# A change to a kernel

A Trainium2 kernel in raw Bass. Each change is traced through the code before it is run; then its result is given, and at the end why.

## The inputs

From the reference program:

~~~python
D_MODEL = 1024
BATCH = 1
SEQ = 512
DEPTH = 2
F32 = jnp.float32
N_BRANCH = 4
ROPE_THETA = 500000.0
NORM_EPS = 1e-6
Q_BLOCK = 128
NEG_INF = -1e30
GDN_HEADS = 4
GDN_DK = 64
GDN_DV = 64
GDN_CONV = 4
GDN_CHUNK = 64
MLA_HEADS = 4
MLA_Q_LORA = 256
MLA_KV_LORA = 128
MLA_NOPE = 64
MLA_ROPE = 32
MLA_DV = 64
RWKV_HEADS = 4
RWKV_DH = 64
RWKV_DECAY_LORA = 64
RWKV_AAA_LORA = 64
RWKV_GATE_LORA = 128
RWKV_GN_EPS = 64e-5
DSA_HEADS = 4
DSA_DH = 64
IDX_HEADS = 8
IDX_DH = 64
IDX_TOPK_MAX = 256
D_FF = 4 * D_MODEL
GDN_QKV = 2 * GDN_HEADS * GDN_DK + GDN_HEADS * GDN_DV
GDN_SPLITS = (GDN_QKV, GDN_HEADS, GDN_HEADS, GDN_HEADS * GDN_DV)
MLA_SPLITS = (MLA_Q_LORA, MLA_KV_LORA, MLA_ROPE)
RWKV_W = RWKV_HEADS * RWKV_DH
RWKV_SPLITS = (RWKV_W, RWKV_W, RWKV_W, RWKV_DECAY_LORA, RWKV_AAA_LORA, RWKV_GATE_LORA)
DSA_W = DSA_HEADS * DSA_DH
DSA_SPLITS = (IDX_HEADS * IDX_DH, IDX_DH, IDX_HEADS, DSA_W, DSA_W, DSA_W)
GATE_SPLITS = (D_MODEL,) * N_BRANCH
~~~

The reference program's inputs, by name, type and shape:

~~~text
x: float32 [1, 512, 1024]
positions: int32 [1, 512]
mix_norm_g: float32 [2, 1024]
w_in: float32 [2, 1024, 7920]
gdn_conv_w: float32 [2, 4, 768]
gdn_a_log: float32 [2, 4]
gdn_dt_bias: float32 [2, 4]
gdn_norm_g: float32 [2, 64]
mla_q_norm_g: float32 [2, 256]
mla_kv_norm_g: float32 [2, 128]
mla_w_uq: float32 [2, 256, 384]
mla_w_ukv: float32 [2, 128, 512]
rwkv_mu: float32 [2, 1024]
rwkv_w0: float32 [2, 256]
rwkv_w_w2: float32 [2, 64, 256]
rwkv_a0: float32 [2, 256]
rwkv_w_a2: float32 [2, 64, 256]
rwkv_w_g2: float32 [2, 128, 256]
rwkv_k_k: float32 [2, 256]
rwkv_k_a: float32 [2, 256]
rwkv_r_k: float32 [2, 4, 64]
rwkv_ln_w: float32 [2, 256]
rwkv_ln_b: float32 [2, 256]
w_out_gdn: float32 [2, 256, 1024]
w_out_mla: float32 [2, 256, 1024]
w_out_rwkv: float32 [2, 256, 1024]
w_out_dsa: float32 [2, 256, 1024]
w_o: float32 [2, 1024, 1024]
mlp_norm_g: float32 [2, 1024]
w_up: float32 [2, 1024, 4096]
w_down: float32 [2, 4096, 1024]
final_norm_g: float32 [1024]
~~~

## The kernel

This version passes the check below. Parts that the changes do not touch are left out, as marked.

~~~python
from contextlib import ExitStack
import numpy as np
import concourse.bass as bass
from concourse import mybir
ALU = mybir.AluOpType
ACT = mybir.ActivationFunctionType
F32 = mybir.dt.float32
F32R = mybir.dt.float32r
I32 = mybir.dt.int32
AX_X = mybir.AxisListType.X
P = 128
T = 512
# ... lines 13 to 15 left out
TT = T // P
C = 64
# ... lines 18 to 34 left out
OUT_RING = 6
SPLIT = 2
# ... lines 37 to 54 left out
UNITS = unit_list()
NU = len(UNITS)
# ... lines 57 to 105 left out
    at, cols = 0, []
# ... lines 107 to 122 left out
def build(nc, x_in, pos_in, wstream, par_in, const_in, tabs, x_dram, out):
    ctx = ExitStack()
    with ctx:
        def sb(name, shape, dt=F32):
            return ctx.enter_context(nc.sbuf_tensor(name, shape, dt))
        def sem(name):
            return ctx.enter_context(nc.semaphore(name))
        h_hi = sb("h_hi", [P, KT, T], F32R)
# ... lines 131 to 142 stand in the diff
        un_z = sb("un_z", [P, 2, 4 * C])
        pc = sb("pc", [P, 2, NC])
        ab = sb("ab", [P, TT, 16])
        gsm = sb("gsm", [P, 6, M])
        m8 = sb("m8", [P, 8])
        sml = sb("sml", [P, 16])
        att = sb("att", [P, 3, 4])
        AQ = 45
        with nc.sbuf_tensor("arena", [P, AQ * T], F32) as arena:
            pass
        parts = sb("parts", [P, 4, KT, T], F32R)
        def ar(q, shape, at=0):
            n = int(np.prod(shape))
            v = arena[:, q * T + at:q * T + at + n]
            if len(shape) == 1:
                return v
            names = " ".join("abcd"[:len(shape)])
            return v.rearrange(f"p ({names}) -> p {names}", **{k: s for k, s in zip("abcd", shape)})
        xT = ar(AQ - KT, (KT, T))
        def cst(name):
            a, w = CONST[name]
            return consts[:, a:a + w]
# ... lines 165 to 170 left out
        S, per, before, key = {}, {}, {}, {}
# ... lines 172 to 184 left out
        out_here = [sem(f"out_here{i}") for i in range(OUT_RING)]
# ... lines 186 to 199 left out
        for name, n in (
# ... lines 201 to 213 left out
            ("g_sq2", 1), ("g_gv", 2), ("g_gr", 1), ("g_gs", 1), ("g_out", 1),
            ("misc_in", 2), ("ab_in", 1),
            ("d_in", 8), ("d_vf", 2), ("d_v", 2), ("d_ik", 2), ("d_rot", 8), ("d_sc", 24), ("d_acc", 24), ("d_bias", 4),
            ("d_ss", 16), ("d_p", 16), ("d_pn", 16), ("d_pt", 16), ("d_o", 16), ("d_kz", 2),
            ("m_in", 2), ("m_sq", 1), ("m_nv", 2), ("m_rec", 1), ("m_rs", 1), ("m_c", 1), ("m_q", 4), ("m_k", 4), ("m_v", 2),
# ... lines 219 to 224 stand in the diff
        def at(l, name, k):
            return l * per[key[name]] + before[name] + k
# ... lines 227 to 253 left out
        def merges_to(g):
            return sum(UNITS[i % NU][0] == "merge" for i in range(g))
        block = ctx.enter_context(nc.Block())
        R = dict(
            rw=ar(0, (4, T + 1)), rm=ar(9, (8, T)), sw=ar(5, (2, T)), cs=ar(7, (2, T)), a=ar(35, (2, T)), g=ar(29, (2, T)),
            p=ar(17, (2, T)), pi=ar(19, (2, T)), pe=ar(21, (2, T)), kk=ar(23, (2, T)), tmp=ar(25, (2, T)),
            rt=ar(27, (2, T)), et=ar(0, (2, T)), bd=ar(31, (2, T)), kd=ar(33, (2, T)),
            bh=ar(39, (2, T)), kh=ar(41, (2, T)), bon=ar(43, (2, T)),
            e_tok=ar(17, (TT, 256)), b_tok=ar(19, (TT, 256)), k_tok=ar(21, (TT, 256)), v_tokz=ar(23, (TT, 2, 256)),
# ... lines 263 to 266 left out
        G = dict(
# ... lines 268 to 271 left out
            e_tok=ar(15, (TT, 256)), v_tok=ar(19, (TT, 256)), b_tok=ar(17, (TT, 256)),
            x=ar(25, (M, C)), y=ar(27, (M, C)), t=ar(29, (M, C)),
            wt=ar(0, (2, T)), up=ar(4, (TT, 256)), o=ar(7, (2, T)), sq2=ar(9, (2, T)),
            g_wide=ar(41, (M * C,)), b_wide=ar(43, (M * C,)),
        )
        conv_out = lambda c: mg[:, (c + 6) % 8, :]
# ... lines 278 to 288 stand in the diff
        xout = ar(0, (TT, D))
# ... lines 290 to 292 left out
        relu = ar(32, (2, T))
        relu2 = ar(34, (2, T))
# ... lines 295 to 302 left out
        def _(sp):
# ... lines 304 to 309 left out
            for g in range(L * NU):
# ... lines 311 to 314 left out
                if UNITS[u][0] == "merge":
                    n = merges_to(g)
                    if n >= OUT_RING:
                        sp.wait_ge(S["mg_done"], n - OUT_RING + 1)
                    sp.dma_start(out_ring[:, n % OUT_RING, :, :], wstream[g, :, KT * P:].rearrange("p (k n) -> p k n", n=P)).then_inc(out_here[n % OUT_RING], 16)
# ... lines 320 to 329 left out
            for half in range(2):
                cols = slice(half * D // 2, (half + 1) * D // 2)
                sp.wait_ge(S["o_tok"], TT * (half + 1))
# ... lines 333 to 335 left out
        def _(pool):
            pool.dma_start(par[:], par_in[0]).then_inc(par_here, 16)
            for g in range(L * NU):
                l, u = divmod(g, NU)
                pool.wait_ge(S["split_hi"], g + 1)
                for half in range(2):
                    ks = slice(4 * half, 4 * half + 4)
# ... lines 343 to 354 stand in the diff
                if UNITS[u] == ("merge", 3, 2):
                    pool.wait_ge(S["d_o"], at(l, "d_o", 16))
                    pool.dma_start(Mv["tab"], tabs[1].rearrange("k p t -> p k t")).then_inc(tab_m_here, 16)
                if UNITS[u] == ("up", 2) and l + 1 < L:
# ... lines 359 to 361 left out
        def _(pe):
            mm = nc.tensor.matmul
# ... lines 364 to 371 left out
            def split_product(g, b, hi, lo, sem_name=None, k0=0):
# ... lines 373 to 382 left out
            def feat_group(want, l, hi, lo, pool, done, sem_name=None, k0=0):
# ... lines 384 to 386 left out
                split_product(g, b, hi, lo, sem_name, k0).then_inc(a_full if pool == "a" else v_full, 1)
            def mean_square(l):
# ... lines 389 to 391 left out
                mm(b[:], cst("ones"), sums[1], start=True, stop=True).then_inc(v_full, 1)
# ... lines 393 to 405 left out
            def gates(l, br, i):
                numbers = []
                for j in range(2):
                    g = begin_unit(("merge", br, 2 * i + j), l)
                    numbers.append(merges_to(g))
                    b, reader, emptied = banks.next("a", "mg_sig")
# ... lines 412 to 430 stand in the diff
                    g = begin_unit(("merge", br, 2 * i + j), l)
                    numbers.append(merges_to(g))
# ... lines 433 to 515 left out
            def scan(l, x, V, fill):
                pe.wait_ge(S[x + "_s0"], at(l, x + "_s0", 1))
                pe.wait_ge(S[x + "_wt"], at(l, x + "_wt", 2))
                for c in range(NC):
                    t, par_ = divmod(c, 2)
                    rows = slice(par_ * C, (par_ + 1) * C)
# ... lines 522 to 556 left out
            def attention(l, x, q_of, k_of, v, fill):
                steps = [(qt, h) for qt in range(TT) for h in range(H)]
                for i in range(len(steps) + 3):
                    if i < len(steps):
                        qt, h = steps[i]
                        b, reader, emptied = banks.next("v", x + "_ss")
                        pe.wait_ge(reader, emptied)
                        mm(b[:, 0:(qt + 1) * P], q_of(h, qt), k_of(h, (qt + 1) * P), start=True, stop=True).then_inc(v_full, 1)
                    if 2 <= i < len(steps) + 2:
                        j = i - 2
                        qt, h = steps[j]
                        b, reader, emptied = banks.next("a", x + "_pt")
                        pe.wait_ge(reader, emptied)
                        pe.wait_ge(S[x + "_pn"], at(l, x + "_pn", j + 1))
                        for k in range(qt + 1):
                            ins = nc.tensor.transpose(b[:, k * P:(k + 1) * P], V_ss(x)[:, j % 4, k * P:(k + 1) * P], cst("ident"))
                        ins.then_inc(a_full, 1)
                    if i >= 3:
                        j = i - 3
                        qt, h = steps[j]
                        b, reader, emptied = banks.next("v", x + "_o")
                        pe.wait_ge(reader, emptied)
                        pe.wait_ge(S[x + "_pt"], at(l, x + "_pt", j + 1))
                        rows = slice((h % 2) * C, (h % 2 + 1) * C)
                        for k in range(qt + 1):
                            ins = mm(b[rows, 0:P], v[:, k, h * C:(h + 1) * C], V_pt(x)[:, j % 2, k, :],
                                     start=k == 0, stop=k == qt)
                        ins.then_inc(v_full, 1)
                    fill(i)
# ... lines 586 to 597 left out
            for l in range(L):
# ... lines 599 to 609 left out
                def low_rank(weights, act_tile):
                    for f in range(2):
                        b, reader, emptied = banks.next("a", "r_lora")
                        pe.wait_ge(reader, emptied)
                        mm(b[:], weights[:, f * P:(f + 1) * P], act_tile, start=True, stop=True).then_inc(a_full, 1)
# ... lines 615 to 651 left out
                block_sums(l, "r_sq2", 1, R["sq"], 2, "r_gv")
# ... lines 653 to 661 stand in the diff
                        b, reader, emptied = banks.next("a", "g_feat")
                        pe.wait_ge(reader, emptied)
                        for t in range(TT):
                            m = t * H + 2 * f
                            wide = G["g_wide" if src == "g" else "b_wide"][:, m * C:(m + 2) * C]
                            ins = mm(b[:, t * P:(t + 1) * P], wide, cst(rhs), start=True, stop=True)
                        ins.then_inc(a_full, 1)
                b, reader, emptied = banks.next("v", "g_gc")
                pe.wait_ge(reader, emptied)
# ... lines 671 to 678 stand in the diff
                pair_matrices(G["co"][:, 2:4, :], G["co"][:, 0:2, :], "g")
# ... lines 680 to 689 left out
                for i in range(10):
# ... lines 691 to 696 left out
                    if i == 1:
                        for nm in ("dup", "dup_rot"):
                            b, reader, emptied = banks.next("v", "d_ik")
                            pe.wait_ge(reader, emptied)
                            mm(b[:], cst(nm), misc[:, 1, :], start=True, stop=True).then_inc(v_full, 1)
                    if 2 <= i:
                        j = i - 2
                        src = Dv["iq"][:, j, :] if j < 4 else Dv["q"][:, j - 4, :] if j < 6 else Dv["k"][:, j - 6, :]
                        b, reader, emptied = banks.next("v", "d_rot")
                        pe.wait_ge(reader, emptied)
# ... lines 707 to 712 stand in the diff
                    for t2 in range(2):
                        for f in range(2):
                            t = 2 * half + t2
                            ins = nc.tensor.transpose(b[:, t2 * 256 + f * P:t2 * 256 + (f + 1) * P], Dv["vf"][:, f, t * P:(t + 1) * P], cst("ident"))
                    ins.then_inc(a_full, 1)
# ... lines 718 to 728 stand in the diff
                pe.wait_ge(S["d_kz"], at(l, "d_kz", 2))
# ... lines 730 to 738 stand in the diff
                for k in range(2):
                    ins = mm(b[:], cst("ones"), Mv["sq"][:, k, :], start=k == 0, stop=k == 1)
                ins.then_inc(v_full, 1)
# ... lines 742 to 748 stand in the diff
                    pe.wait_ge(reader, emptied)
                    for k in range(2):
                        ins = mm(b[0:96, :], pr("uq")[:, k * 384 + h * 96:k * 384 + (h + 1) * 96], Mv["cq"][:, k, :], start=k == 0, stop=k == 1)
                    ins.then_inc(a_full, 1)
                for h in range(H):
                    b, reader, emptied = banks.next("a", "m_k")
                    pe.wait_ge(reader, emptied)
                    mm(b[0:64, :], pr("ukv")[:, h * P:h * P + C], misc[:, 0, :], start=True, stop=True).then_inc(a_full, 1)
# ... lines 757 to 766 left out
                mm(b[0:96, :], cst("rot_m")[64:96, 0:96], misc[64:96, 1, :], start=True, stop=True).then_inc(v_full, 1)
                for h in range(H):
                    b, reader, emptied = banks.next("v", "m_rot")
# ... lines 770 to 776 stand in the diff
                pe.wait_ge(S["m_v"], at(l, "m_v", 2))
                numbers = []
                pieces = gate_pieces(l, 1, 0, numbers)
# ... lines 780 to 790 stand in the diff
                    else:
                        feat_group(("wo", i), l, mg_hi, mg_lo, "v", "wo_done")
                for q in range(QUARTERS + 1):
# ... lines 794 to 800 left out
                    if q >= 1:
                        for i in range(8):
                            hi, lo = up_hi[(q - 1) % 2], up_lo[(q - 1) % 2]
# ... lines 804 to 818 left out
        def _(act):
# ... lines 820 to 824 left out
            def invert(l, x, V, fill):
                for half in range(2):
                    act.wait_ge(a_full, filled.next())
                    b = filled.bank()
                    act_fn(V["t"][:, half * M // 2:(half + 1) * M // 2, :], bank_m(b), ACT.Copy).then_inc(S[x + "_ti"], 1)
                for n in range(len(LEVELS)):
                    fill(n)
            def tok(l, x, V, names):
                for nm in names:
                    for half in range(2):
                        act.wait_ge(a_full, filled.next())
                        b = filled.bank()
                        if nm == "v_tokz":
                            for p in range(2):
                                rows = slice(p * C, (p + 1) * C)
# ... lines 840 to 844 left out
            def after_inverse(l, x, V):
                for p_ in range(2):
# ... lines 847 to 849 left out
                    act_fn(wt[:, :, p_, :], bank_m(b), ACT.Copy).then_inc(S[x + "_wt"], 1)
                for half in range(2):
                    act.wait_ge(a_full, filled.next())
                    b = filled.bank()
                    act_fn(V["up"][:, 2 * half:2 * half + 2, :], b[:].rearrange("p (t n) -> p t n", n=256), ACT.Copy).then_inc(S[x + "_u"], 1)
            def outputs(l, x, V, fill):
                for c in range(NC):
                    act.wait_ge(a_full, filled.next())
                    b = filled.bank()
# ... lines 859 to 864 stand in the diff
                    b = filled.bank()
                    n = sigs[0]
                    if n >= 2:
                        act.wait_ge(S["mg_done"], n - 1)
# ... lines 869 to 874 stand in the diff
                    n = sigs[0] + (i == GATE_STEPS[11])
                    if n >= 2:
# ... lines 877 to 882 stand in the diff
                    n = sigs[0]
# ... lines 884 to 886 left out
            def split_next():
                g = units[0]
                if g < L * NU:
                    act.wait_ge(w_here[g % RING], 16 * (g // RING + 1))
                    act_fn(w_hi[:, g % SPLIT, :, :], ring[:, g % RING, :, :],
                           ACT.Copy).then_inc(S["split_hi"], 1)
# ... lines 893 to 897 left out
            def norm_root(l, parts=True):
                act.wait_ge(S["n_rec"], at(l, "n_rec", 1))
                act_fn(root, root, ACT.Sqrt).then_inc(S["n_rs"], 1)
                if parts:
                    for k in range(KT):
                        act.wait_ge(S["n_g"], at(l, "n_g", k + 1))
                        act_fn(h_hi[:, k, :], mg[:, k, :], ACT.Copy).then_inc(S["n_hi"], 1)
            def attention(l, x, V, fill):
                steps = [(qt, h) for qt in range(TT) for h in range(H)]
                for i in range(len(steps) + 3):
                    if i < len(steps):
                        qt, h = steps[i]
                        n = (qt + 1) * P
                        act.wait_ge(S[x + "_ss"], at(l, x + "_ss", i + 1))
                        act_fn(V["ss"][:, i % 4, 0:n], V["ss"][:, i % 4, 0:n], ACT.Exp, bias=att[:, 0, i % 4:i % 4 + 1], accum_out=att[:, 1, i % 4:i % 4 + 1]).then_inc(S[x + "_p"], 1)
                    if 2 <= i < len(steps) + 2:
                        j = i - 2
                        qt, h = steps[j]
                        act.wait_ge(a_full, filled.next())
                        b = filled.bank()
                        if j >= 2:
                            act.wait_ge(S[x + "_o"], at(l, x + "_o", j - 1))
                        act_fn(V["pt"][:, j % 2, 0:qt + 1, :], b[:, 0:(qt + 1) * P].rearrange("p (k n) -> p k n", n=P), ACT.Copy).then_inc(S[x + "_pt"], 1)
                    fill(i)
            split_next()
            split_next()
            for l in range(L):
# ... lines 925 to 963 left out
                act_fn(R["tmp"], R["tmp"], ACT.Sqrt).then_inc(S["r_l2s"], 1)
                take_rw(6)
                act.wait_ge(S["r_cum"], at(l, "r_cum", 1))
                act_fn(R["p"], R["cs"], ACT.Exp, scale=-DECAY).then_inc(S["r_dec"], 1)
                act_fn(R["pi"], R["cs"], ACT.Exp, scale=DECAY).then_inc(S["r_dec"], 1)
                act.wait_ge(S["r_ex"], at(l, "r_ex", 1))
                act_fn(R["pe"], R["sw"], ACT.Exp, scale=-DECAY).then_inc(S["r_dec"], 1)
                take_rw(7)
                for i in range(2):
                    act.wait_ge(a_full, filled.next())
                    b = filled.bank()
                    act_fn(misc[:, i, :], b[:], ACT.Copy).then_inc(S["misc_in"], 1)
# ... lines 976 to 978 left out
                act_fn(ab[:, :, :], b[:].rearrange("p (t n) -> p t n", n=P)[:, :, 96:112], ACT.Copy).then_inc(S["ab_in"], 1)
                for i in range(6):
                    act.wait_ge(a_full, filled.next())
                    b = filled.bank()
                    act_fn(G["ci"][:, i, :], b[:], ACT.Copy).then_inc(S["g_in"], 1)
# ... lines 984 to 993 left out
                for i in range(2):
                    act.wait_ge(a_full, filled.next())
                    b = filled.bank()
                    act_fn(G["zi"][:, i, :], b[:], ACT.Copy).then_inc(S["g_z"], 1)
# ... lines 998 to 1001 left out
# ... lines 1002 to 1007 stand in the diff
                act_fn(sml[:, 8:12], pr("a_log"), ACT.Exp).then_inc(S["g_t2"], 1)
                act.wait_ge(act_step, l + 1)
                act_fn(gsm[:, 1, :], gsm[:, 1, :], ACT.Ln, bias=1.0).then_inc(S["g_sp"], 1)
                for i in range(6):
# ... lines 1012 to 1015 left out
                    act_fn(dst, b[:], ACT.Exp if i < 4 else ACT.Copy).then_inc(S["g_feat"], 1)
# ... lines 1017 to 1029 left out
                def rectify(qt):
                    n = (qt + 1) * P
                    for h in range(8):
# ... lines 1033 to 1035 left out
                        if i >= 2:
# ... lines 1037 to 1042 stand in the diff
                        act.wait_ge(S["g_gr"], at(l, "g_gr", 1))
                        act_fn(G["sq2"], G["sq2"], ACT.Sqrt).then_inc(S["g_gs"], 1)
                    act.wait_ge(a_full, filled.next())
                    b = filled.bank()
                    dst = Dv["iq"][:, i, :] if i < 4 else Dv["q"][:, i - 4, :] if i < 6 else Dv["k"][:, i - 6, :]
                    act_fn(dst, b[:], ACT.Copy).then_inc(S["d_in"], 1)
                    split_next()
                for f in range(2):
                    act.wait_ge(a_full, filled.next())
                    b = filled.bank()
                    act_fn(Dv["vf"][:, f, :], b[:], ACT.Copy).then_inc(S["d_vf"], 1)
                    split_next()
                for half in range(2):
                    act.wait_ge(a_full, filled.next())
                    b = filled.bank()
                    act_fn(Dv["v"][:, 2 * half:2 * half + 2, :], b[:].rearrange("p (t n) -> p t n", n=256), ACT.Copy).then_inc(S["d_v"], 1)
                for qt in range(1, TT):
# ... lines 1060 to 1062 left out
                    if qt == 2:
                        for j in range(2):
                            act.wait_ge(a_full, filled.next())
                            b = filled.bank()
                            act_fn(Mv["cq"][:, j, :], b[:], ACT.Copy).then_inc(S["m_in"], 1)
# ... lines 1068 to 1073 stand in the diff
                act_fn(Mv["rs"], Mv["rs"], ACT.Sqrt).then_inc(S["m_rs"], 1)
                merge_sig(l)
                for h in range(H):
                    act.wait_ge(a_full, filled.next())
                    b = filled.bank()
                    act_fn(Mv["q"][0:96, h, :], b[0:96, :], ACT.Copy).then_inc(S["m_q"], 1)
                for h in range(H):
                    act.wait_ge(a_full, filled.next())
                    b = filled.bank()
                    act_fn(Mv["k"][0:64, h, :], b[0:64, :], ACT.Copy).then_inc(S["m_k"], 1)
                for half in range(2):
                    act.wait_ge(a_full, filled.next())
                    b = filled.bank()
# ... lines 1087 to 1092 stand in the diff
                    if i:
                        merge_sig(l)
                    for m in range(mg_tile, mg_tile + 2):
                        act.wait_ge(S["mg_done"], at(l, "mg_done", 24 + m + 1))
                        act_fn(mg_hi[:, m, :], mg[:, m, :], ACT.Copy).then_inc(S["mg_hi"], 1)
                    mg_tile += 2
                act.wait_ge(x_back, 16 * (l + 1))
                for m in range(8):
                    act.wait_ge(S["wo_done"], at(l, "wo_done", m + 1))
                    act_fn(h_hi[:, m, :], xT[:, m, :], ACT.Copy, scale=pr("mlp_g", m)).then_inc(S["n_hi"], 1)
# ... lines 1103 to 1123 left out
            for half in range(2):
                for t in range(TT):
                    act.wait_ge(a_full, filled.next())
                    b = filled.bank()
                    act_fn(xout[:, t, half * T:(half + 1) * T], b[:], ACT.Copy).then_inc(S["o_tok"], 1)
        @block.vector
        def _(dve):
# ... lines 1131 to 1146 left out
            MUL, ADD, SUB = ALU.mult, ALU.add, ALU.subtract
# ... lines 1148 to 1189 left out
            def invert(l, x, V, fill):
# ... lines 1191 to 1195 left out
                for n, s in enumerate(LEVELS):
# ... lines 1197 to 1205 left out
                    for ms in halves:
                        dve.wait_ge(v_full, filled.next())
                        b = filled.bank()
                        v.tensor_tensor(V["x"][:, ms, :], V["x"][:, ms, :], bank3(b, C), SUB).then_inc(S[x + "_x"], 1)
                    fill(n)
            def scan(l, x, V, fill):
# ... lines 1212 to 1214 left out
                for c in range(NC):
                    t, par_ = divmod(c, 2)
                    rows = slice(par_ * C, (par_ + 1) * C)
                    dve.wait_ge(v_full, filled.next())
                    b = filled.bank()
                    v.tensor_tensor(un_z[rows, par_, :], V["up"][rows, t, :], b[rows, 0:4 * C], SUB).then_inc(S[x + "_ws"], 1)
# ... lines 1221 to 1232 left out
            def merge(l, first=False):
                for _ in range(2):
                    n = merged[0]
                    m = n % 8
                    dve.wait_ge(v_full, filled.next())
                    b = filled.bank()
                    dve.wait_ge(S["mg_sig"], n + 1)
                    s = sg[:, n % 2, :]
                    if first:
                        v.tensor_tensor(mg[:, m, :], b[:], s, MUL).then_inc(S["mg_done"], 1)
                        dve.wait_ge(S["mg_done"], reached("mg_done"))
                    else:
                        tt(s, b[:], s, MUL)
# ... lines 1246 to 1252 stand in the diff
                        qt, h = steps[i]
                        n = (qt + 1) * P
                        dve.wait_ge(v_full, filled.next())
                        b = filled.bank()
                        if i >= 4:
                            dve.wait_ge(S[x + "_pt"], at(l, x + "_pt", i - 3))
                        ss = V["ss"][:, i % 4, 0:n]
                        stt(ss, b[:, 0:n], scale, bias(qt), MUL, ADD)
                        v.tensor_reduce(att[:, 0, i % 4:i % 4 + 1], ss, AX_X, ALU.max, negate=True).then_inc(S[x + "_ss"], 1)
                        reached(x + "_ss")
                    if 1 <= i <= len(steps):
                        j = i - 1
                        qt, h = steps[j]
                        n = (qt + 1) * P
                        dve.wait_ge(S[x + "_p"], at(l, x + "_p", j + 1))
                        link(v.reciprocal(att[:, 2, j % 4:j % 4 + 1], att[:, 1, j % 4:j % 4 + 1]))
                        ss = V["ss"][:, j % 4, 0:n]
                        v.tensor_scalar(ss, ss, att[:, 2, j % 4:j % 4 + 1], None, MUL).then_inc(S[x + "_pn"], 1)
                        reached(x + "_pn")
                    if i >= 3:
                        qt, h = steps[i - 3]
# ... lines 1274 to 1280 stand in the diff
            link(v.memset(misc[:], 0.0))
# ... lines 1282 to 1290 left out
            for l in range(L):
                dve.wait_ge(par_here, 16 * (l + 1))
                norm(l, "mix_g")
                if l == 0:
# ... lines 1295 to 1307 left out
                    for i in range(2):
# ... lines 1309 to 1311 left out
                        v.tensor_scalar(cos, cos, -2.0, 1.0, MUL, ADD).then_inc(S["tab"], 1)
                        dve.wait_ge(S["tab"], reached("tab"))
# ... lines 1314 to 1329 left out
                v.tensor_tensor(R["tmp"], R["kk"], R["kk"], MUL).then_inc(S["r_sq"], 1)
# ... lines 1331 to 1344 left out
                    v.tensor_scalar(R["tmp"][:, f, :], b[:], EPS, None, ADD).then_inc(S["r_l2"], 1)
# ... lines 1346 to 1357 left out
                    v.scalar_tensor_tensor(R["tmp"][:, f, :], k_[:, f, :], pr("r_k", f), r_[:, f, :], MUL, MUL).then_inc(S["r_bsq"], 1)
# ... lines 1359 to 1425 left out
                tt(R["o"], R["o"], R["sq"], MUL)
# ... lines 1427 to 1434 stand in the diff
                dve.wait_ge(S["ab_in"], at(l, "ab_in", 1))
                th = lambda i: gsm[:, i, :].rearrange("p (t h) -> p t h", h=H)
                tt(th(0), ab[:, :, 0:4], pr("dt").unsqueeze(1).to_broadcast([P, TT, H]), ADD)
# ... lines 1438 to 1490 left out
                v.reciprocal(G["sq2"], G["sq2"]).then_inc(S["g_gr"], 1)
# ... lines 1492 to 1498 stand in the diff
                link(v.memset(Dv["ikz"], 0.0))
                dve.wait_ge(v_full, filled.next())
                b = filled.bank()
                for hp in range(2):
                    hr = slice(hp * C, (hp + 1) * C)
                    ins = v.tensor_tensor(Dv["ikz"][hr, hp, :], b[hr, :], cos[hr, :], MUL)
# ... lines 1505 to 1508 left out
                v.tensor_tensor(Dv["tmp"], b[:], sin, MUL).then_inc(S["d_ik"], 1)
# ... lines 1510 to 1513 left out
                def select(qt):
# ... lines 1515 to 1528 left out
                    src = sc
                    for r in range(TOPK // 8):
                        link(v.max(m8[:], src))
                        if r < TOPK // 8 - 1:
                            link(v.match_replace(wk, m8[:], src, -3e38))
                            src = wk
# ... lines 1535 to 1541 left out
                    v.tensor_scalar(Dv["bias"][:, qt, 0:n], gt, -NEG, NEG, MUL, ADD).then_inc(S["d_bias"], 1)
# ... lines 1543 to 1548 stand in the diff
                    b = filled.bank()
                    tt(Dv["tmp"], b[:], sin, MUL)
                    tt(x_, x_, cos, MUL)
                    v.tensor_tensor(x_, x_, Dv["tmp"], ADD).then_inc(S["d_rot"], 1)
                    dve.wait_ge(S["d_rot"], reached("d_rot"))
                for hp in range(2):
                    v.tensor_scalar(Dv["kz"][:, :, hp, :], Dv["k"], hm[hp], None, MUL).then_inc(S["d_kz"], 1)
                    dve.wait_ge(S["d_kz"], reached("d_kz"))
                for qt in range(1, TT):
                    if qt > 1:
# ... lines 1559 to 1565 stand in the diff
                link(v.memset(Mv["bias"], 0.0))
                v.tensor_copy(Mv["bias"][:, 3 * P:T], cst("causal")).then_inc(S["m_bias"], 1)
                dve.wait_ge(S["m_bias"], reached("m_bias"))
                dve.wait_ge(S["m_in"], at(l, "m_in", 2))
                tt(Mv["sq"][:, 0:2, :], Mv["cq"], Mv["cq"], MUL)
                v.tensor_tensor(Mv["sq"][:, 2, :], misc[:, 0, :], misc[:, 0, :], MUL).then_inc(S["m_sq"], 1)
# ... lines 1572 to 1576 left out
                v.tensor_scalar(Mv["rs"][:, 0, :], b[:], 1.0 / 256, EPS, MUL, ADD).then_inc(S["m_nv"], 1)
# ... lines 1578 to 1580 left out
                v.tensor_scalar(Mv["rs"][:, 1, :], b[:], 1.0 / 128, EPS, MUL, ADD).then_inc(S["m_nv"], 1)
                dve.wait_ge(S["m_nv"], reached("m_nv"))
                v.reciprocal(Mv["rs"], Mv["rs"]).then_inc(S["m_rec"], 1)
# ... lines 1584 to 1587 left out
                v.scalar_tensor_tensor(misc[:, 0, :], misc[:, 0, :], pr("kv_g", 0), Mv["rs"][:, 1, :], MUL, MUL).then_inc(S["m_c"], 1)
# ... lines 1589 to 1592 left out
                v.tensor_tensor(Mv["tmp"][rp, :], b[rp, :], sin, MUL).then_inc(S["m_krb"], 1)
                dve.wait_ge(S["m_krb"], reached("m_krb"))
                tt(Mv["kr"][rp, :], misc[rp, 1, :], cos, MUL)
                for h in range(H):
                    v.tensor_tensor(Mv["k"][rp, h, :], Mv["kr"][rp, :], Mv["tmp"][rp, :], ADD).then_inc(S["m_kr"], 1)
                    dve.wait_ge(S["m_kr"], reached("m_kr"))
                for h in range(H):
                    dve.wait_ge(v_full, filled.next())
                    b = filled.bank()
                    tt(Mv["tmp"][rp, :], b[rp, :], sin, MUL)
                    x_ = Mv["q"][rp, h, :]
                    tt(x_, x_, cos, MUL)
# ... lines 1605 to 1611 stand in the diff
                    if i >= 1:
                        for m in range(2 * i - 2, 2 * i):
                            dve.wait_ge(S["mg_hi"], at(l, "mg_hi", m + 1))
                            v.tensor_tensor(mg_lo[:, m, :], mg[:, m, :], mg_hi[:, m, :].bitcast(F32), SUB).then_inc(S["mg_lo"], 1)
# ... lines 1616 to 1627 left out
                for q in range(QUARTERS + 1):
                    if q < QUARTERS:
                        for i in range(8):
# ... lines 1631 to 1635 left out
                            v.tensor_tensor(up_lo[q % 2][:, i, :], relu2[:, n % 2, :], up_hi[q % 2][:, i, :].bitcast(F32), SUB).then_inc(S["up_done"], 1)
# ... lines 1637 to 1648 left out
def stream_layout(w):
# ... lines 1650 to 1653 left out
    for l in range(L):
        wi = w["w_in"][l]
        for u, unit in enumerate(UNITS):
# ... lines 1657 to 1674 left out
            elif kind == "merge":
                br = unit[1]
# ... lines 1677 to 1690 left out
        at, n = PAR[name]
# ... lines 1692 to 1711 left out
def kernel(**inputs):
# ... lines 1713 to 1715 left out
    arrays = {
        "in_x": np.ascontiguousarray(w["x"][0]),
        "in_pos": np.ascontiguousarray(w["positions"][0]),
        "in_w": stream_layout(w),
# ... lines 1720 to 1726 stand in the diff
    out = nc.dram_tensor("out_x", (T, D), F32, kind="ExternalOutput").ap()
# ... lines 1728 to 1730 left out
~~~

## The check

Each version is built for the chip and then run in the instruction-level simulator with its race detector on. The run must end, and the outputs must be finite and agree with the reference within bounds. A version can fail by a data race, a semaphore race, a deadlock, NaN or inf, wrong values, a read of memory that it has not written, or a refusal by the build. The simulator fills memory that was never written with NaN and refuses most reads of bytes that still belong to an earlier tile.

## Change 1, to the kernel above

~~~diff
--- before.py
+++ after.py
@@ -131,12 +131,16 @@
         h_lo = sb("h_lo", [P, KT, T], F32R)
         mg = sb("mg", [P, KT, T])
         ring = sb("ring", [P, RING, KT, P])
-        out_ring = sb("out_ring", [P, OUT_RING, 2, P])
+        out_hi = sb("out_hi", [P, OUT_RING, 2, P], F32R)
+        with nc.sbuf_tensor("out_ring", [P, OUT_RING, 2, P], F32) as out_ring:
+            pass
+        out_lo = sb("out_lo", [P, OUT_RING, 2, P], F32R)
         w_hi = sb("w_hi", [P, SPLIT, KT, P], F32R)
         w_lo = sb("w_lo", [P, SPLIT, KT, P], F32R)
         consts = sb("consts", [P, NCONST])
         par = sb("par", [P, NPAR])
-        yo = sb("yo", [P, 2, 2, T])
+        y_hi = sb("y_hi", [P, 2, T], F32R)
+        y_lo = sb("y_lo", [P, 2, T], F32R)
         misc = sb("misc", [P, 2, T])
         sg = sb("sg", [P, 2, T])
         s_z = sb("s_z", [P, 2, 2, C])
@@ -219,6 +223,7 @@
             ("m_rot", 4), ("m_kr", 4), ("m_krb", 1),
             ("m_bias", 1),
             ("m_ss", 16), ("m_p", 16), ("m_pn", 16), ("m_pt", 16), ("m_o", 16),
+            ("y_hi", 8), ("y_lo", 8), ("ow_hi", 32), ("ow_lo", 32),
             ("mg_sig", 32), ("mg_raw", 4), ("mg_done", 32), ("mg_hi", 8), ("mg_lo", 8), ("wo_done", 8), ("up_relu", 32), ("up_sq", 32), ("up_hi", 32), ("up_done", 32), ("g_zs", 1), ("r_s0", 1), ("g_s0", 1), ("down_done", 8 * QUARTERS),
         ):
             ev(name, n)
@@ -278,11 +283,11 @@
         Dv = dict(
             rl=ar(0, (2, T)), sc=ar(2, (T,)), wk=ar(3, (T,)), gt=ar(4, (T,)), eq=ar(5, (T,)), cum=ar(6, (T,)), bias=ar(7, (TT, T)),
             ss=ar(11, (4, T)), iq=ar(15, (4, T)), q=ar(19, (2, T)), k=ar(21, (2, T)), vf=ar(23, (2, T)), pt=ar(23, (2, TT, P)),
-            v=ar(25, (TT, 256)), tab=ar(27, (2, T)), ikz=ar(29, (2, T)), kz=ar(31, (2, 2, T)), tmp=ar(35, (T,)),
+            v=ar(25, (TT, 256)), tab=ar(27, (2, T)), ikz=ar(29, (2, T)), kz=ar(31, (2, 2, T)), tmp=ar(35, (T,)), y=ar(39, (2, T)),
         )
         Mv = dict(
             cq=ar(37, (2, T)), sq=ar(2, (3, T)), rs=ar(5, (2, T)), q=ar(7, (4, T)), k=ar(11, (4, T)), v=ar(15, (TT, 256)),
-            tab=ar(17, (2, T)), tmp=ar(19, (T,)), bias=ar(20, (T,)), kr=ar(21, (T,)),
+            tab=ar(17, (2, T)), y=ar(28, (2, T)), tmp=ar(19, (T,)), bias=ar(20, (T,)), kr=ar(21, (T,)),
             ss=ar(22, (4, T)), pt=ar(26, (2, TT, P)),
         )
         xin = ar(0, (TT, D))
@@ -343,12 +348,17 @@
                     raw = ring[:, g % RING, ks, :]
                     ins = nc.gpsimd.tensor_tensor(w_lo[:, g % SPLIT, ks, :], raw, w_hi[:, g % SPLIT, ks, :].bitcast(F32), ALU.subtract)
                 ins.then_inc(S["split_lo"], 1)
+                if g >= SPLIT and UNITS[(g - SPLIT) % NU][0] == "merge":
+                    n = merges_to(g - SPLIT)
+                    pool.wait_ge(S["ow_hi"], n + 1)
+                    slot = n % OUT_RING
+                    nc.gpsimd.tensor_tensor(out_lo[:, slot, :, :], out_ring[:, slot, :, :], out_hi[:, slot, :, :].bitcast(F32), ALU.subtract).then_inc(S["ow_lo"], 1)
                 if g == 3:
                     for i in range(2):
                         pool.wait_ge(S["tab"], i + 1)
                         pool.dma_start(tabs[i, 0], POS["cos"][:, i, :]).then_inc(tab_out, 16)
                         pool.dma_start(tabs[i, 1], POS["sin"][:, i, :]).then_inc(tab_out, 16)
-                if UNITS[u] == ("ds", 0):
+                if UNITS[u] == ("ds", 1):
                     pool.wait_ge(tab_out, 64)
                     pool.wait_ge(S["g_u"], at(l, "g_u", 2))
                     pool.dma_start(Dv["tab"], tabs[0].rearrange("k p t -> p k t")).then_inc(tab_d_here, 16)
@@ -412,19 +422,19 @@
                     pe.wait_ge(reader, emptied)
                     split_product(g, b, h_hi, h_lo).then_inc(a_full, 1)
                 return numbers
-            def merge(l, br, slot, i, output=None):
-                numbers = gates(l, br, i)
-                if output:
-                    pe.wait_ge(S[output], at(l, output, per[output]))
-                merge_outputs(slot, numbers)
-            def merge_outputs(slot, numbers):
-                for j in range(2):
+            def merge(l, br, i):
+                merge_outputs(gates(l, br, i))
+            def merge_outputs(numbers):
+                for n in numbers:
                     b, reader, emptied = banks.next("v", "mg_done")
                     pe.wait_ge(reader, emptied)
-                    n = numbers[j]
-                    pe.wait_ge(out_here[n % OUT_RING], 16 * (n // OUT_RING + 1))
+                    pe.wait_ge(S["ow_lo"], n + 1)
+                    hi, lo = out_hi[:, n % OUT_RING], out_lo[:, n % OUT_RING]
                     for k in range(2):
-                        ins = mm(b[:], out_ring[:, n % OUT_RING, k, :], yo[:, slot, k, :], start=k == 0, stop=k == 1)
+                        mm(b[:], hi[:, k, :], y_hi[:, k, :], start=k == 0, stop=False)
+                        mm(b[:], hi[:, k, :], y_lo[:, k, :], start=False, stop=False)
+                    for k in range(2):
+                        ins = mm(b[:], lo[:, k, :], y_hi[:, k, :], start=False, stop=k == 1)
                     ins.then_inc(v_full, 1)
             def gate_pieces(l, br, i, numbers):
                 for j in range(2):
@@ -653,9 +663,9 @@
                 block_sums(l, "g_sq", 1, G["sq"], 4, "g_l2")
                 numbers = gates(l, 2, 0)
                 more = gates(l, 2, 1)
-                pe.wait_ge(S["r_out"], at(l, "r_out", 1))
-                merge_outputs(0, numbers)
-                merge_outputs(0, more)
+                pe.wait_ge(S["y_lo"], at(l, "y_lo", 2))
+                merge_outputs(numbers)
+                merge_outputs(more)
                 pe.wait_ge(S["g_g"], at(l, "g_g", 2))
                 for src, rhs in (("g", "upto"), ("g", "after"), ("b", "ident")):
                     for f in range(2):
@@ -671,8 +681,8 @@
                 mm(b[:, 0:M], cst("upto"), gsm[:, 4, :], start=True, stop=True).then_inc(v_full, 1)
                 for half in range(2):
                     chunk_products("v", "g_row", half, G["g_of"], lambda m, p_: cst("upto")[quarter(p_), quarter(p_)])
-                merge(l, 2, 0, 2)
-                merge(l, 2, 0, 3)
+                merge(l, 2, 2)
+                merge(l, 2, 3)
                 pe.wait_ge(S["g_prep"], at(l, "g_prep", 1))
                 transposes((G["et"], G["vb"], G["bh"]), "g")
                 pair_matrices(G["co"][:, 2:4, :], G["kb"], "g")
@@ -707,6 +717,7 @@
                         pe.wait_ge(S["d_in"], at(l, "d_in", j + 1))
                         mm(b[:], cst("rot_d"), src, start=True, stop=True).then_inc(v_full, 1)
                 pe.wait_ge(S["d_vf"], at(l, "d_vf", 2))
+                pe.wait_ge(S["y_lo"], at(l, "y_lo", 4))
                 for half in range(2):
                     b, reader, emptied = banks.next("a", "d_v")
                     pe.wait_ge(reader, emptied)
@@ -718,11 +729,11 @@
                 for qt in range(1, TT):
                     if qt > 1:
                         index_scores(qt)
-                    merge(l, 0, 1, qt - 1)
+                    merge(l, 0, qt - 1)
                     if qt == 2:
                         for i in range(2):
                             feat_group(("cq", i), l, h_hi, h_lo, "a", "m_in")
-                merge(l, 0, 1, 3)
+                merge(l, 0, 3)
                 numbers = []
                 pieces = gate_pieces(l, 3, 0, numbers)
                 pe.wait_ge(S["d_rot"], at(l, "d_rot", 8))
@@ -730,9 +741,9 @@
                 attention(l, "d", lambda h, qt: Dv["q"][:, h // 2, qt * P:(qt + 1) * P],
                           lambda h, n: Dv["kz"][:, h // 2, h % 2, 0:n], Dv["v"], lambda i: next(pieces) if i in GATE_STEPS else None)
                 more = gates(l, 3, 1)
-                pe.wait_ge(S["d_o"], at(l, "d_o", 16))
-                merge_outputs(0, numbers)
-                merge_outputs(0, more)
+                pe.wait_ge(S["y_lo"], at(l, "y_lo", 6))
+                merge_outputs(numbers)
+                merge_outputs(more)
                 pe.wait_ge(S["m_sq"], at(l, "m_sq", 1))
                 b, reader, emptied = banks.next("v", "m_nv")
                 pe.wait_ge(reader, emptied)
@@ -742,7 +753,7 @@
                 b, reader, emptied = banks.next("v", "m_nv")
                 pe.wait_ge(reader, emptied)
                 mm(b[:], cst("ones"), Mv["sq"][:, 2, :], start=True, stop=True).then_inc(v_full, 1)
-                merge(l, 3, 0, 2)
+                merge(l, 3, 2)
                 pe.wait_ge(S["m_c"], at(l, "m_c", 1))
                 for h in range(H):
                     b, reader, emptied = banks.next("a", "m_q")
@@ -770,7 +781,7 @@
                     pe.wait_ge(reader, emptied)
                     pe.wait_ge(S["m_q"], at(l, "m_q", h + 1))
                     mm(b[0:96, :], cst("rot_m")[0:96, 0:96], Mv["q"][0:96, h, :], start=True, stop=True).then_inc(v_full, 1)
-                merge(l, 3, 0, 3)
+                merge(l, 3, 3)
                 pe.wait_ge(S["m_rot"], at(l, "m_rot", 4))
                 pe.wait_ge(S["m_kr"], at(l, "m_kr", 4))
                 pe.wait_ge(S["m_k"], at(l, "m_k", 4))
@@ -780,11 +791,11 @@
                 attention(l, "m", lambda h, qt: Mv["q"][0:96, h, qt * P:(qt + 1) * P],
                           lambda h, n: Mv["k"][0:96, h, 0:n], Mv["v"], lambda i: next(pieces) if i in GATE_STEPS else None)
                 more = gates(l, 1, 1)
-                pe.wait_ge(S["m_o"], at(l, "m_o", 16))
-                merge_outputs(1, numbers)
-                merge_outputs(1, more)
+                pe.wait_ge(S["y_lo"], at(l, "y_lo", 8))
+                merge_outputs(numbers)
+                merge_outputs(more)
                 for i in range(2, 4):
-                    merge(l, 1, 1, i)
+                    merge(l, 1, i)
                 for i in range(8):
                     if i == 0:
                         feat_group(("wo", i), l, mg_hi, mg_lo, "v", "wo_done", "mg_lo", at(l, "mg_lo", 0))
@@ -859,6 +870,15 @@
                     act_fn(V["o"][:, :, c * C:(c + 1) * C], b[:, 0:P].rearrange("p (f n) -> p f n", n=C), ACT.Copy).then_inc(S[x + "_o"], 1)
                     fill(c)
             sigs = [0]
+            def split_out(n):
+                slot = n % OUT_RING
+                act.wait_ge(out_here[slot], 16 * (n // OUT_RING + 1))
+                act_fn(out_hi[:, slot, :, :], out_ring[:, slot, :, :], ACT.Copy).then_inc(S["ow_hi"], 1)
+            def high_output(l, src, need, k, branch):
+                act.wait_ge(S[need], at(l, need, k))
+                act.wait_ge(S["mg_done"], at(l, "mg_done", 8 * branch))
+                for f in range(2):
+                    act_fn(y_hi[:, f, :], src[:, f, :], ACT.Copy).then_inc(S["y_hi"], 1)
             def merge_sig(l):
                 for _ in range(2):
                     act.wait_ge(a_full, filled.next())
@@ -869,6 +889,7 @@
                     act_fn(sg[:, n % 2, :], b[:], ACT.Sigmoid).then_inc(S["mg_sig"], 1)
                     sigs[0] += 1
                     split_next()
+                    split_out(n)
             def piecewise_sig(l, i):
                 if i in (GATE_STEPS[5], GATE_STEPS[11]):
                     act.wait_ge(f_full, filled_f.next())
@@ -877,6 +898,7 @@
                         act.wait_ge(S["mg_done"], n - 1)
                     act_fn(sg[:, n % 2, :], filled_f.bank()[:], ACT.Copy).then_inc(S["mg_raw"], 1)
                     split_next()
+                    split_out(n)
             def late_sig(l):
                 act.wait_ge(S["mg_raw"], filled_f.n)
                 for _ in range(2):
@@ -1002,6 +1024,7 @@
                 act.wait_ge(S["r_gr"], at(l, "r_gr", 1))
                 act_fn(R["sq"], R["sq"], ACT.Sqrt).then_inc(S["r_gs"], 1)
                 merge_sig(l)
+                high_output(l, R["o"], "r_out", 1, 0)
                 merge_sig(l)
                 act.wait_ge(S["g_t1"], at(l, "g_t1", 1))
                 act_fn(gsm[:, 1, :], gsm[:, 1, :], ACT.Exp).then_inc(act_step, 1)
@@ -1037,6 +1060,8 @@
                             act.wait_ge(S["d_acc"], at(l, "d_acc", i - 1))
                         act_fn(Dv["rl"][:, i % 2, 0:n], b[:, 0:n], ACT.Relu).then_inc(S["d_sc"], 1)
                 for i in range(8):
+                    if i == 4:
+                        high_output(l, G["o"], "g_out", 1, 1)
                     if i == 7:
                         rectify(1)
                     if i == 2:
@@ -1068,6 +1093,7 @@
                             split_next()
                 merge_sig(l)
                 attention(l, "d", Dv, lambda i: piecewise_sig(l, i))
+                high_output(l, Dv["y"], "d_o", 16, 2)
                 late_sig(l)
                 merge_sig(l)
                 act.wait_ge(S["m_rec"], at(l, "m_rec", 1))
@@ -1087,6 +1113,7 @@
                     act_fn(Mv["v"][:, 2 * half:2 * half + 2, :], b[:].rearrange("p (t n) -> p t n", n=256), ACT.Copy).then_inc(S["m_v"], 1)
                 merge_sig(l)
                 attention(l, "m", Mv, lambda i: piecewise_sig(l, i))
+                high_output(l, Mv["y"], "m_o", 16, 3)
                 late_sig(l)
                 mg_tile = 0
                 for i in range(4):
@@ -1246,7 +1273,11 @@
                         v.tensor_tensor(mg[:, m, :], mg[:, m, :], s, ADD).then_inc(S["mg_done"], 1)
                         dve.wait_ge(S["mg_done"], reached("mg_done"))
                     merged[0] += 1
-            def attention(l, x, V, scale, bias, slot, fill):
+            def low_output(l, src, branch):
+                for f in range(2):
+                    dve.wait_ge(S["y_hi"], at(l, "y_hi", 2 * branch + f + 1))
+                    v.tensor_tensor(y_lo[:, f, :], src[:, f, :], y_hi[:, f, :].bitcast(F32), SUB).then_inc(S["y_lo"], 1)
+            def attention(l, x, V, scale, bias, fill):
                 steps = [(qt, h) for qt in range(TT) for h in range(H)]
                 for i in range(len(steps) + 3):
                     if i < len(steps):
@@ -1274,7 +1305,7 @@
                         dve.wait_ge(v_full, filled.next())
                         b = filled.bank()
                         rows = slice((h % 2) * C, (h % 2 + 1) * C)
-                        v.tensor_copy(yo[rows, slot, h // 2, qt * P:(qt + 1) * P], b[rows, 0:P]).then_inc(S[x + "_o"], 1)
+                        v.tensor_copy(V["y"][rows, h // 2, qt * P:(qt + 1) * P], b[rows, 0:P]).then_inc(S[x + "_o"], 1)
                         dve.wait_ge(S[x + "_o"], reached(x + "_o"))
                     fill(i)
             link(v.memset(un_z[:], 0.0))
@@ -1427,8 +1458,9 @@
                 for f in range(2):
                     ts(R["o"][:, f, :], R["o"][:, f, :], pr("ln_w", f), pr("ln_b", f), MUL, ADD)
                 tt(R["o"], R["o"], R["bon"], ADD)
-                v.tensor_tensor(yo[:, 0, :, :], R["o"], R["g"], MUL).then_inc(S["r_out"], 1)
+                v.tensor_tensor(R["o"], R["o"], R["g"], MUL).then_inc(S["r_out"], 1)
                 dve.wait_ge(S["r_out"], reached("r_out"))
+                low_output(l, R["o"], 0)
                 link(v.reciprocal(G["rs"][:, 2:4, :], G["rs"][:, 2:4, :]))
                 merge(l, True)
                 merge(l, True)
@@ -1492,7 +1524,7 @@
                 dve.wait_ge(S["g_gr"], reached("g_gr"))
                 dve.wait_ge(S["g_gs"], at(l, "g_gs", 1))
                 stt(G["o"], G["o"], pr("gdn_g", 0), G["sq2"], MUL, MUL)
-                v.tensor_tensor(yo[:, 1, :, :], G["o"], G["z"], MUL).then_inc(S["g_out"], 1)
+                v.tensor_tensor(G["o"], G["o"], G["z"], MUL).then_inc(S["g_out"], 1)
                 dve.wait_ge(S["g_out"], reached("g_out"))
                 dve.wait_ge(tab_d_here, 16 * (l + 1))
                 cos, sin = Dv["tab"][:, 0, :], Dv["tab"][:, 1, :]
@@ -1543,6 +1575,7 @@
                     dve.wait_ge(S["d_bias"], reached("d_bias"))
                 for i in range(8):
                     if i == 4:
+                        low_output(l, G["o"], 1)
                         select(1)
                     x_ = Dv["iq"][:, i, :] if i < 4 else Dv["q"][:, i - 4, :] if i < 6 else Dv["k"][:, i - 6, :]
                     dve.wait_ge(v_full, filled.next())
@@ -1559,7 +1592,8 @@
                         select(qt)
                     merge(l)
                 merge(l)
-                attention(l, "d", Dv, C ** -0.5, lambda qt: Dv["bias"][:, qt, 0:(qt + 1) * P] if qt else cst("causal"), 0, lambda i: None)
+                attention(l, "d", Dv, C ** -0.5, lambda qt: Dv["bias"][:, qt, 0:(qt + 1) * P] if qt else cst("causal"), lambda i: None)
+                low_output(l, Dv["y"], 2)
                 dve.wait_ge(tab_m_here, 16 * (l + 1))
                 rp = slice(64, 96)
                 cos, sin = Mv["tab"][rp, 0, :], Mv["tab"][rp, 1, :]
@@ -1605,7 +1639,8 @@
                     v.tensor_tensor(x_, x_, Mv["tmp"][rp, :], ADD).then_inc(S["m_rot"], 1)
                     dve.wait_ge(S["m_rot"], reached("m_rot"))
                 merge(l)
-                attention(l, "m", Mv, 96 ** -0.5, lambda qt: Mv["bias"][:, (3 - qt) * P:T], 1, lambda i: None)
+                attention(l, "m", Mv, 96 ** -0.5, lambda qt: Mv["bias"][:, (3 - qt) * P:T], lambda i: None)
+                low_output(l, Mv["y"], 3)
                 for i in range(5):
                     if i < 4:
                         merge(l)
@@ -1720,7 +1755,7 @@
         "in_par": par_layout(w),
         "in_const": CONST_ARRAY,
     }
-    nc = bacc.Bacc("TRN2", target_bir_lowering=False, num_devices=1)
+    nc = bacc.Bacc("TRN2", target_bir_lowering=False, num_devices=1, dynamic_dma_scratch_size=8192)
     aps = [nc.dram_tensor(n, a.shape, mybir.dt.from_np(a.dtype), kind="ExternalInput").ap() for n, a in arrays.items()]
     tabs = nc.dram_tensor("tabs", (2, 2, P, T), F32, kind="Internal").ap()
     x_dram = nc.dram_tensor("x_dram", (P, KT, T), F32, kind="Internal").ap()
~~~

### Trace

1. Diff by hunk.
- Buffers: `out_hi` is new. `out_ring` becomes a released tensor with `out_lo` after it. `yo` becomes `y_hi` and `y_lo`.
- Semaphores: `y_hi`/`y_lo` (8 per layer), `ow_hi`/`ow_lo` (32).
- Arena: `Dv["y"]` in units 39-40, `Mv["y"]` in 28-29.
- Pool: makes `out_lo` two units late; the `Dv["tab"]` load moves from `("ds", 0)` to `("ds", 1)`.
- PE: `merge_outputs` issues six F32R products per bank and waits on `ow_lo`; waits on `y_lo` 2, 4, 6, 8 are added.
- ACT: `split_out` after `split_next`, and four `high_output` calls.
- DVE: four `low_output` calls; results go to `R["o"]`, `G["o"]` and `V["y"]`.
- Builder: DMA scratch is set to 8192.

2. Space. `out_hi` costs 6·2·128·4 = 6144 B. `out_lo` takes the released 6144 B, and `yo` (8192 B) becomes 4096 + 4096. Growth is 6144 B against a scratch reduction from 16 KiB to 8 KiB, which the Trainium skill's SBUF page gives as the default carve-out. Net demand falls by 2048 B. Does the smaller ring still serve Pool's DMAs? A 128-row `par` load puts about 8 data descriptors and one completion on each engine, and the table loads about 16; at 16 B each these are small. The total semaphore count cannot be formed from the printed lines; four are added.

3. Aliasing. `out_ring` closes before `out_lo` opens with the same byte shape, so both name the same bytes. Pool's subtraction is then elementwise in place. ACT also reads `out_ring`. Pool waits `S["ow_hi"], n + 1`, which fires after that read, and ACT had waited for `out_here`, so the landed DMA is covered too.

4. Slot reuse. Merge n=6 reuses slot 0. SP waits `mg_done >= 1`. That value follows DVE's use of product 0, whose PE reads waited for `ow_lo >= 1`. ACT's write of `out_hi[0]` for n=6 waits for `out_here[0] >= 32`, hence for the same chain. Pool's read of old `out_hi[0]` precedes `ow_lo` 1. For n=63 the slot is 3 and the wait is 16·11 = 176, the eleventh load of that slot (3, 9, ..., 63).

5. Does Pool stall against ACT? For merge unit g, the sig step splits unit g+2 and then runs `split_out(n)`. Pool at g+2 waits `split_hi >= g+3`, posts `split_lo`, then waits `ow_hi >= n+1`, the very next ACT product. ACT's `out_here` wait needs `mg_done >= n-5`, weaker than its own earlier `n - 1`. `piecewise_sig` uses n and n+1 in order, and `late_sig` is unchanged. Pool therefore stays supplied, and the final merges are handled at `wo` units.

6. The moved table load. Suppose the last gdn-phase merge is directly before `("ds", 0)`. Its low part is made at `("ds", 1)`, and PE needs it before reaching the work that gives `g_u`. In iteration `("ds", 1)` the `ow_lo` block stands before `pool.wait_ge(S["g_u"], ...)`, so PE is released first. A wait at ds 0 would have closed a cycle; this placement does not. At `("merge", 3, 2)` Pool waits for `d_o` 16. PE's attention finishes without output products and gates 0 and 1 already have their `split_lo`. No cycle forms.

7. First branch. ACT runs sig 0-1, then `high_output` on `r_out`, then sig 2-3. Sig 2 needs `mg_done >= 1`, which needs `y_lo` 2. `high_output` comes before sig 2, so this resolves. DVE's `low_output` waits for ACT, which needs PE's gates after `block_sums(... "g_l2")`. Could DVE still owe that bank read? DVE takes the reciprocal of `G["rs"][:, 2:4, :]` directly after `low_output`, with no bank taken between, so those sums are already out. PE's `g_feat` products follow its `y_lo` wait, so ACT's `g_feat` writes cannot overtake reads of `R["o"]`. The exact place of `R["o"]` is not printed.

8. Second branch. ACT at i=4 waits for `g_out` and `mg_done` 8. DVE posts `g_out` after `g_gs`, which ACT gives at i=2. DVE's `low_output` at its i=4 waits for `y_hi` 3 and 4. PE waits for `y_lo` 4 only after all eight rotation products have been issued. ACT's i=4 step does not wait for `select(1)`, so that select's need for ACT's i=7 closes no loop.

9. Life of `G["o"]`, units 7-8. `Dv["bias"]` covers 7-10 and is first written in `select(1)`, which stands after `low_output`. `low_output` waits for both ACT reads. Meanwhile `iq` uses 15-18, `q`/`k` 19-22, `rl` 0-1, `ikz` 29-30 and `tab` 27-28. None reaches 7-8.

10. `Dv["y"]` in 39-40: `cq` holds 37-38, `kz` ends at 34 and `tmp` is 35. `xT` covers 37-44, but its reload must also spare `cq` until the `m_q` products, which PE issues after `y_lo` 6. The SP wait itself is in left-out lines. `Mv["y"]` in 28-29: `pt` is 1024 elements, 26-27, so they are disjoint. `mg_hi` is written after `mg_done` 25, which follows `y_lo` 8. Four heads and four query tiles write both row halves and both planes, so every byte read is written.

11. Reuse of `y_hi`/`y_lo`. `high_output` for branches 0-3 waits for `mg_done` 0, 8, 16, 24 in the layer, meaning all earlier output products were consumed. `low_output` waits for `y_hi` and inherits that. PE's `y_lo` wait covers `y_hi` as well. ACT waits for `d_o` 16 and `m_o` 16 after its attention; both come from PE and DVE work needing no later ACT step.

12. Arithmetic and legality. Each bank gets start on hi0·yhi0 only, then hi0·ylo0, hi1·yhi1, hi1·ylo1, lo0·yhi0 and lo1·yhi1 with stop. By the PSUM page, one `first_mm` and then accumulation gives the sum. The omitted lo·lo term is tiny. Both operands are F32R, rounded by ACT, DVE or Pool; Pool touches only SBUF, and the N=512 output fills one bank.

13. Weighing. No certain fault appears. The riskiest new access is Pool's in-place write of `out_lo` over `out_ring`, closed by `pool.wait_ge(S["ow_hi"], n + 1)` and by SP's `mg_done` wait. What remains open is in unseen lines: the arena place of `R["o"]`, the SP reload wait, and the semaphore total. The forecast is a pass.

Verdict before the run: it passes the check (chance of passing: 81 in 100).

### Result

The version passed the check. It also gave the right result on a Trainium2 chip.

## Why change 1 passed

A near version produced NaN or inf:

~~~text
NonfiniteError: dt.float32@arena_set+18944:[[23040, 128], [1, 512]]_acted has 32768 nonfinite elements, 50%
~~~

From that version to this one:

~~~diff
--- before.py
+++ after.py
@@ -1061,6 +1061,7 @@
                         act_fn(Dv["rl"][:, i % 2, 0:n], b[:, 0:n], ACT.Relu).then_inc(S["d_sc"], 1)
                 for i in range(8):
+                    if i == 4:
+                        high_output(l, G["o"], "g_out", 1, 1)
                     if i == 7:
-                        high_output(l, G["o"], "g_out", 1, 1)
                         rectify(1)
                     if i == 2:
@@ -1575,4 +1576,5 @@
                 for i in range(8):
                     if i == 4:
+                        low_output(l, G["o"], 1)
                         select(1)
                     x_ = Dv["iq"][:, i, :] if i < 4 else Dv["q"][:, i - 4, :] if i < 6 else Dv["k"][:, i - 6, :]
@@ -1586,5 +1588,4 @@
                     v.tensor_scalar(Dv["kz"][:, :, hp, :], Dv["k"], hm[hp], None, MUL).then_inc(S["d_kz"], 1)
                     dve.wait_ge(S["d_kz"], reached("d_kz"))
-                low_output(l, G["o"], 1)
                 for qt in range(1, TT):
                     if qt > 1:
~~~

The easiest place to break was the life of `G["o"]`. The gated product used to go to `yo`; now it stays in arena planes 7 and 8. `Dv["bias"]` is `ar(7, (TT, T))`, so `select(1)` writes `Dv["bias"][:, 1, 0:n]`, the first 256 columns of plane 8, which is the second plane of `G["o"]`.

What keeps it right is `low_output(l, G["o"], 1)` standing before `select(1)` at `i == 4`. Its wait on `y_hi` covers the ACT reads. ACT makes that part at its own `i == 4`, before the `rectify(1)` that `select(1)` needs.

In the near version ACT still copied `G["o"]` before `rectify(1)`, so `y_hi` was sound. DVE, however, subtracted after the rotation loop. `y_lo` then came from bias values built with `-NEG, NEG`; `NEG_INF` in the inputs is -1e30, and the line that sets `NEG` is not printed.

The message reports 32768 of 65536 elements, 128 rows by 256 columns, which matches `n` for `qt` 1. Its offset 18944 is 37·512, the first plane of `xT` (also of `cq`). Likely the huge values passed through the merge and `wo` into `xT`; the message does not name the source. That the overwrite decides the case comes from the code.

The trace in hindsight. The forecast was right. Step 9 decided it: it set `Dv["bias"]` at 7-10 against `G["o"]` at 7-8 and closed this with `low_output` before `select(1)`, exactly the lines that differ in the near version. Step 8 supplied the other half, that the early placement closes no wait loop. Step 13 nevertheless named the in-place `out_lo` write as riskiest, not this overlap.

Steps 5 and 6 rested on the unprinted unit order, step 7 on the place of `R["o"]`, step 10 on SP's reload wait, and step 2 on the unseen semaphore total. The simulator pass settles those for this build and run. The chip result was also right, with the smaller DMA scratch.

To carry over. When a result stops being copied out and stays in a shared arena, list every later view over its units and check that the last read, including a delayed low-part subtraction on the same engine, stands before the first overwrite.
